# A change to a kernel

A Trainium2 kernel in Tile for eight cores. Each change is traced through the code before it is run; then its result is given, and at the end why.

## The inputs

From the reference program:

~~~python
D_MODEL = 1024
BATCH = 1
SEQ = 256
DEPTH = 2
CHUNK = 64
Q_BLOCK = 128
SSD_HEADS = 16
SSD_HEAD_DIM = 64
SSD_INNER = SSD_HEADS * SSD_HEAD_DIM
SSD_GROUPS = 2
SSD_STATE = 128
SSD_CONV = 4
SSD_CONV_DIM = SSD_INNER + 2 * SSD_GROUPS * SSD_STATE
SB_HEADS = 8
SB_HEAD_DIM = 64
SB_WIDTH = SB_HEADS * SB_HEAD_DIM
MLA_HEADS = 8
MLA_Q_RANK = 256
MLA_KV_RANK = 128
MLA_NOPE = 64
MLA_ROPE = 32
MLA_V = 64
ROPE_THETA = 10000.0
FOX_HEADS = 8
FOX_HEAD_DIM = 64
FOX_WIDTH = FOX_HEADS * FOX_HEAD_DIM
EVEN_IN = SSD_INNER + SSD_CONV_DIM + SSD_HEADS + 3 * SB_WIDTH
EVEN_OUT = SSD_INNER + SB_WIDTH
ODD_IN = MLA_Q_RANK + MLA_KV_RANK + MLA_ROPE + 3 * FOX_WIDTH + FOX_HEADS
ODD_OUT = MLA_HEADS * MLA_V + FOX_WIDTH
MOE_GROUPS = 4
MOE_EXPERTS_PER_GROUP = 4
MOE_EXPERTS = MOE_GROUPS * MOE_EXPERTS_PER_GROUP
MOE_TOP_K = 2
MOE_FF = 256
DEEPNORM_ALPHA = (2.0 * DEPTH) ** 0.25
DEEPNORM_BETA = (8.0 * DEPTH) ** -0.25
LN_EPS = 1e-5
RMS_EPS = 1e-6
N_EVEN = (DEPTH + 1) // 2
~~~

## The kernel

This version passes the check below.

~~~python
import math
import ml_dtypes
import numpy as np
from concourse import mybir, bass
AF = mybir.ActivationFunctionType
ALU = mybir.AluOpType
AX = mybir.AxisListType
BF = mybir.dt.bfloat16
F32 = mybir.dt.float32
RG = [list(range(8))]
NEG = -1.0e30
ALPHA = 4.0 ** 0.25
DBG = None
def input_shard_spec():
    c = ("core_a", "core_b", "hbm")
    return {
        "moe_w_gate": (None, c, None, None),
        "moe_w_up": (None, c, None, None),
        "moe_w_down": (None, c, None, None),
        "od_w_q_up": (None, None, c),
        "od_w_kv_up": (None, None, c),
    }
def _consts():
    sel = np.zeros((8, 61, 16), np.float32)
    for r in range(8):
        for ct, j in enumerate((r, 8 + r // 4, 10 + r // 4)):
            for k in range(4):
                sel[r, k * 12 + j, ct * 5 + k] = 1.0
            sel[r, 48 + j, ct * 5 + 4] = 1.0
        sel[r, 60, 15] = 1.0
    selg = np.zeros((8, 16, 2, 128), np.float32)
    for r in range(8):
        selg[r, 2 * r, 0] = selg[r, 2 * r + 1, 1] = 1.0
    inv = 10000.0 ** (-(np.arange(0, 32, 2, dtype=np.float32) / 32.0))
    ang = np.arange(256, dtype=np.float32)[None, :] * inv[:, None].astype(np.float32)
    cos, sin = np.cos(ang), np.sin(ang)
    rope = np.concatenate([cos, cos, -sin, sin], 0)
    return sel.astype(ml_dtypes.bfloat16), selg.astype(ml_dtypes.bfloat16), rope.astype(np.float32)
def kernel(tc, ins, outs):
    nc = tc.nc
    V, S, G, T = nc.vector, nc.scalar, nc.gpsimd, nc.tensor
    out = outs[0]
    sel_np, selg_np, rope_np = _consts()
    MSC = 1.0 / math.sqrt(96.0)
    d_sel, d_selg = nc.inline_tensor(sel_np, name="cst_s"), nc.inline_tensor(selg_np, name="cst_g")
    d_rope = nc.inline_tensor(rope_np, name="cst_r")
    ET = mybir.EngineType
    NOSYNC = mybir.DependencyInfo(mybir.DependencyClass.NoSync, mybir.DependencyReason.DATA)
    SYNC = mybir.DependencyInfo(mybir.DependencyClass.Sync, mybir.DependencyReason.DATA)
    def dep(a, b, info=NOSYNC):
        tc.add_manual_dep(a.ins, b.ins.name, info, reason="order")
    phase = {"pre": None, "acts": []}
    def act_set(name):
        p = S.preload_act_table_set(name)
        for a in phase["acts"]:
            dep(p, a)
        phase["pre"], phase["acts"] = p, []
    def A(o, i, func, **kw):
        r = S.activation(o, i, func, **kw)
        if phase["pre"] is not None:
            dep(r, phase["pre"])
        phase["acts"].append(r)
        return r
    opened = {}
    def mm(o, l, r, start, stop):
        q0, n = o.base_partition(), o.shape[0]
        quads = range(q0 // 32, (q0 + n + 31) // 32)
        have = opened.setdefault(o.name, {})
        first = [q for q in quads if q not in have]
        assert not first or len(first) == len(quads)
        i = T.matmul(o, lhsT=l, rhs=r, start=bool(first), stop=stop, skip_group_check=True)
        for q in quads:
            if first:
                have[q] = i
            else:
                dep(i, have[q])
        return i
    with tc.sbuf_pool(name="sb", bufs=1) as pool, tc.sbuf_pool(name="rot", bufs=2) as rot, tc.psum_pool(name="ps", bufs=7) as psp, tc.psum_pool(name="pw", bufs=1) as pwp, tc.manual_schedule(engines={ET.PE, ET.SP}):
        cnt = [0]
        def sb(shape, dt=BF, name=None):
            cnt[0] += 1
            return pool.tile(shape, dt, name=f"{name or 't'}_{cnt[0]}")
        def tmp(shape, dt, tag):
            cnt[0] += 1
            return rot.tile(shape, dt, name=f"{tag}_{cnt[0]}", tag=tag)
        def ps(shape=(128, 512), dt=F32):
            cnt[0] += 1
            return psp.tile(list(shape), dt, name=f"p_{cnt[0]}", tag="bank")
        wt = sb([128, 512], BF, "wt")
        V.memset(wt[:], 0.0)
        pwt = pwp.tile([128, 512], F32, name="pwt")
        def warm(n):
            for _ in range(n):
                T.matmul(pwt[:], lhsT=wt[:, 0:128], rhs=wt[:], start=True, stop=True, skip_group_check=True)
        warm(6)
        act_set("natural_log_exp_and_others")
        x = ins["x"][0]
        zer = sb([128, 128], BF, "zer")
        G.memset(zer[:], 0.0)
        one_b = sb([128, 128], BF, "one_b")
        G.memset(one_b[:], 1.0)
        def mask(o, src, cmp, fill, sgn):
            G.affine_select(out=o, in_=src, pattern=[[sgn, 128]], compare_op=cmp, fill=fill, base=0, channel_multiplier=-sgn)
        cb = sb([128, 768], BF, "cb")
        ident, neg_strict, neg_causal, neg_causal_r = (cb[:, 128 * i_:128 * i_ + 128] for i_ in range(4))
        TRI = cb[:, 512:768]
        mask(ident, zer[:], ALU.not_equal, 1.0, 1)
        mask(neg_strict, zer[:], ALU.is_gt, NEG, 1)
        mask(TRI[:, 0:128], one_b[:], ALU.is_ge, 0.0, 1)
        G.memset(TRI[:, 128:256], 1.0)
        msk3 = sb([128, 384], BF, "msk3")
        G.tensor_copy(msk3[:, 0:256], TRI)
        G.tensor_copy(msk3[:, 256:384], TRI[:, 0:128])
        NTRI = sb([128, 256], BF, "NTRI")
        G.memset(NTRI[:, 128:256], -1.0)
        mask(NTRI[:, 0:128], NTRI[:, 128:256], ALU.is_ge, 0.0, -1)
        mask(neg_causal_r, zer[:], ALU.is_ge, NEG, -1)
        sel2 = sb([128, 64], F32, "sel2")
        for q_ in range(2):
            for c_ in range(2):
                b_ = 64 + 32 * q_
                G.tensor_copy(sel2[b_:b_ + 32, 32 * c_:32 * c_ + 32], ident[b_:b_ + 32, b_:b_ + 32])
        neg_chunk_r = sb([128, 128], BF, "ncr")
        G.memset(neg_chunk_r[:], 0.0)
        G.memset(neg_chunk_r[0:64, 64:128], NEG)
        xt = sb([128, 2, 1024], BF, "xt")
        nc.sync.dma_start(out=xt[:, 0], in_=x[0:128])
        nc.sync.dma_start(out=xt[:, 1], in_=x[128:256])
        pid = nc.sync.partition_id()
        W = ins["ev_w_in"][0].rearrange("(k p) f -> p k f", p=128)
        wtm = sb([128, 8, 66], BF, "wtm")
        wcv = pool.tile([128, 3, 8, 128], BF, name="wcv", tag="win")
        wqk = sb([128, 8, 128], BF, "wqk")
        wz = sb([128, 8, 128], BF, "wz")
        nc.sync.dma_start(out=wqk[:, :, 0:64], in_=W[:, :, bass.ds(pid * 64 + 2576, 64)])
        nc.sync.dma_start(out=wqk[:, :, 64:128], in_=W[:, :, bass.ds(pid * 64 + 3088, 64)])
        nc.sync.dma_start(out=wtm[:, :, 64:66], in_=W[:, :, bass.ds(pid * 2 + 2560, 2)])
        nc.sync.dma_start(out=wtm[:, :, 0:64], in_=W[:, :, bass.ds(pid * 64 + 3600, 64)])
        rowv = sb([1, 48], BF, "rowv")
        v1 = sb([61, 128], BF, "v1")
        selt = sb([61, 16], BF, "selt")
        nc.sync.dma_start(out=rowv[:, 0:2], in_=ins["ev_dt_bias"][0:1, bass.ds(pid * 2, 2)])
        nc.sync.dma_start(out=rowv[:, 2:4], in_=ins["ev_a_log"][0:1, bass.ds(pid * 2, 2)])
        nc.sync.dma_start(out=wcv[:, 0], in_=W[:, :, bass.ds(pid * 128 + 1024, 128)])
        nc.sync.dma_start(out=v1[0:48, :], in_=ins["ev_conv_w"][0].rearrange("k (j p) -> (k j) p", p=128))
        nc.sync.dma_start(out=v1[48:60, :], in_=ins["ev_conv_b"][0].rearrange("(j p) -> j p", p=128))
        grp = pid // 4
        nc.sync.dma_start(out=wcv[:, 1], in_=W[:, :, bass.ds(grp * 128 + 2048, 128)])
        nc.sync.dma_start(out=v1[60:61, :], in_=ins["ev_norm_g"][0:1, bass.ds(pid * 128, 128)])
        nc.sync.dma_start(out=selt[:], in_=d_sel[bass.ds(pid, 1)].rearrange("o k m -> (o k) m"))
        nc.sync.dma_start(out=rowv[:, 4:6], in_=ins["ev_d_skip"][0:1, bass.ds(pid * 2, 2)])
        nc.sync.dma_start(out=wcv[:, 2], in_=W[:, :, bass.ds(grp * 128 + 2304, 128)])
        nc.sync.dma_start(out=wz[:], in_=W[:, :, bass.ds(pid * 128, 128)])
        wo0y = pool.tile([128, 8, 1024], BF, name="wo0y", tag="wo")
        wo0s = sb([64, 8, 1024], BF, "wo0s")
        wr = sb([128, 2, 8, 20], BF, "wr")
        br = sb([1, 2, 20], BF, "br")
        mg, mu, md = [], [], []
        for l in range(2):
            mg.append(pool.tile([128, 2, 8, 256], BF, name=f"mg{l}", tag=f"mg{l}"))
            mu.append(pool.tile([128, 2, 8, 256], BF, name=f"mu{l}", tag=f"mu{l}"))
            md.append(pool.tile([128, 2, 2, 1024], BF, name=f"md{l}", tag=f"md{l}"))
        def load_wo0():
            wo = ins["ev_w_out"][0]
            nc.sync.dma_start(out=wo0s[:], in_=wo[1024:1536].rearrange("(k p) f -> p k f", p=64))
            load_wo0y(0)
        def load_wo0y(q):
            r0, r1 = ((0, 2), (2, 4), (4, 7), (7, 8))[q]
            return nc.sync.dma_start(out=wo0y[:, r0:r1], in_=ins["ev_w_out"][0][128 * r0:128 * r1].rearrange("(k p) f -> p k f", p=128))
        def load_router(l):
            r = [nc.sync.dma_start(out=wr[:, l, :, 0:4], in_=ins["moe_w_group"][l].rearrange("(k p) e -> p k e", p=128))]
            nc.sync.dma_start(out=wr[:, l, :, 4:20], in_=ins["moe_w_expert"][l].rearrange("(k p) e -> p k e", p=128))
            nc.sync.dma_start(out=br[:, l, 0:4], in_=ins["moe_b_group"][l:l + 1, :])
            nc.sync.dma_start(out=br[:, l, 4:20], in_=ins["moe_b_expert"][l:l + 1, :])
            return r
        def load_gu(l, es=(0, 1), part=0):
            r = []
            for e in es:
                if part in (0, 1):
                    r.append(nc.sync.dma_start(out=mg[l][:, e], in_=ins["moe_w_gate"][l, e].rearrange("(k p) f -> p k f", p=128)))
                if part in (0, 2):
                    r.append(nc.sync.dma_start(out=mu[l][:, e], in_=ins["moe_w_up"][l, e].rearrange("(k p) f -> p k f", p=128)))
            return r
        def load_md(l, es=(0, 1)):
            r = []
            for e in es:
                r.append(nc.sync.dma_start(out=md[l][:, e], in_=ins["moe_w_down"][l, e].rearrange("(k p) f -> p k f", p=128)))
            return r
        v2 = sb([67, 128], BF, "v2")
        selg = sb([16, 2, 128], BF, "selg")
        def late_loads(part):
            r = []
            for n, nm in enumerate(("ln1_g", "ln1_b", "ln2_g", "ln2_b")):
                if (n < 3) == (part == 1):
                    continue
                r.append(nc.sync.dma_start(out=v2[16 * n:16 * n + 16, :], in_=ins[nm][:, :].rearrange("l (k p) -> (l k) p", p=128)))
            if part == 0:
                return r
            r.append(nc.sync.dma_start(out=v2[64:66, :], in_=ins["od_q_norm_g"][0].rearrange("(k p) -> k p", p=128)))
            r.append(nc.sync.dma_start(out=v2[66:67, :], in_=ins["od_kv_norm_g"][0].rearrange("(k p) -> k p", p=128)))
            r.append(nc.sync.dma_start(out=selg[:], in_=d_selg[bass.ds(pid, 1)].rearrange("o e j m -> (o e) j m")))
            return r
        load_wo0()
        o1024 = sb([128, 128], BF, "o1024")
        G.memset(o1024[:], 1.0 / 1024)
        o256 = sb([128, 128], BF, "o256")
        G.memset(o256[:], 1.0 / 256)
        o128 = sb([128, 128], BF, "o128")
        G.memset(o128[:], 1.0 / 128)
        eps = sb([128, 2], F32, "eps")
        G.memset(eps[:, 0:1], 1e-5)
        G.memset(eps[:, 1:2], 1e-6)
        def dbg(name, ap):
            if DBG == name:
                t = sb(list(ap.shape), BF, "dbg")
                V.tensor_copy(t[:], ap)
                n = 1
                for s_ in ap.shape[1:]:
                    n *= s_
                o = out.tensor if False else out[0]
                nc.sync.dma_start(out=o.flatten()[0:ap.shape[0] * n].rearrange("(p f) -> p f", f=n), in_=t[:])
                return True
        xT = sb([128, 8, 256], BF, "xT")
        for a in range(2):
            for h in range(2):
                p = ps([128, 4, 128], BF)
                for k in range(4):
                    T.transpose(p[:, k, :], xt[:, a, (4 * h + k) * 128:(4 * h + k + 1) * 128], ident)
                if h == 0:
                    V.tensor_copy(xT[:, 0:4, a * 128:a * 128 + 128], p[:])
                else:
                    A(xT[:, 4:8, a * 128:a * 128 + 128], p[:], AF.Copy)
        if dbg("xT", xT[:].rearrange("p k t -> p (k t)")):
            return
        xo = sb([128, 8, 32], F32, "xo")
        G.tensor_copy(xo[:], xT[:, :, bass.ds(nc.gpsimd.partition_id() * 32, 32)])
        def bt(ap):
            return ap.unsqueeze(1).to_broadcast([128, 8, 32])
        def bt4(ap):
            return ap.unsqueeze(1).to_broadcast([128, 4, 32])
        def kk(tiles, k):
            return tiles[k // 4][:, k % 4, :]
        def bk(ap, n):
            return ap.unsqueeze(2).to_broadcast([128, n, 32])
        def v3(p, lo=0):
            return p[:, lo:lo + 256].rearrange("p (k t) -> p k t", t=32)
        pqk = ps()
        for k in range(8):
            mm(pqk[:, 0:256], wqk[:, k], xT[:, k], k == 0, k == 7)
        q0 = sb([64, 256], BF, "q0")
        V.tensor_scalar(q0[:], pqk[0:64, 0:256], 0.125, None, op0=ALU.mult)
        k0 = sb([64, 256], BF, "k0")
        A(k0[:], pqk[64:128, 0:256], AF.Copy)
        pvv = ps()
        for a in range(2):
            for k in range(8):
                mm(pvv[:, 66 * a:66 * a + 66], xT[:, k, a * 128:a * 128 + 128], wtm[:, k, :], k == 0, k == 7)
        pvv3 = pvv[:, 0:132].rearrange("p (a d) -> p a d", a=2)
        pv = ps()
        mm(pv[:, 16:20], one_b[0:1, :], rowv[:, 0:4], True, True)
        hvf = sb([128, 4], F32, "hvf")
        V.tensor_copy(hvf[:], pv[:, 16:20])
        def softplus_cols(xb, shape, name):
            m = sb(shape, F32, name + "m")
            V.tensor_scalar(m[:], xb, 40.0, None, op0=ALU.min)
            A(m[:], m[:], AF.Exp)
            l = sb(shape, F32, name + "l")
            A(l[:], m[:], AF.Ln, bias=1.0)
            o = sb(shape, F32, name + "o")
            V.tensor_tensor(o[:], l[:], xb, op=ALU.max)
            return o
        pcv = [ps() for _ in range(3)]
        pad = sb([128, 4, 259], BF, "pad")
        G.memset(pad[:, :, 0:3], 0.0)
        def proj(ct):
            for k in range(8):
                mm(pcv[ct][:, 0:256], wcv[:, ct, k], xT[:, k], k == 0, k == 7)
        def zlogits(p, last):
            mm(p[:, 0:256], k0[:, 0:128], q0[:], True, False)
            mm(p[:, 0:128], ident, neg_strict, False, last)
            mm(p[:, 256:384], k0[:, 128:256], q0[:, 128:256], True, False)
            mm(p[:, 256:384], ident, neg_strict, False, last)
        pz1 = ps()
        zlogits(pz1, True)
        proj(0)
        dtb = sb([128, 2, 2], F32, "dtb")
        V.tensor_tensor(dtb[:], pvv3[:, :, 64:66], hvf[:, 0:2].unsqueeze(1).to_broadcast([128, 2, 2]), op=ALU.add)
        ea = sb([128, 2], F32, "ea")
        A(ea[:], hvf[:, 2:4], AF.Exp)
        dt = softplus_cols(dtb[:], [128, 2, 2], "dt")
        da = sb([128, 2, 2], F32, "da")
        V.scalar_tensor_tensor(da[:], dt[:], -1.0, ea[:].unsqueeze(1).to_broadcast([128, 2, 2]), op0=ALU.mult, op1=ALU.mult)
        dah = sb([128, 2, 2, 2], BF, "dah")
        V.tensor_copy(dah[:, 0], da[:])
        V.tensor_tensor(dah[:, 1], da[:], dah[:, 0], op=ALU.subtract)
        zc = pool.tile([128, 384], F32, name="zc", tag="zc")
        V.tensor_scalar(zc[:], pz1[:, 0:384], 40.0, None, op0=ALU.min)
        A(zc[:], zc[:], AF.Exp)
        lz = pool.tile([128, 384], F32, name="lz", tag="lz")
        A(lz[:], zc[:], AF.Ln, bias=1.0)
        v0 = sb([128, 2, 64], BF, "v0")
        V.tensor_copy(v0[:], pvv3[:, :, 0:64])
        spz = sb([128, 384], F32, "spz")
        V.tensor_tensor(spz[:], lz[:], pz1[:, 0:384], op=ALU.max)
        sph_ = sb([128, 2, 384], BF, "sphl")
        A(sph_[:, 0], spz[:], AF.Copy)
        sphlo = V.tensor_tensor(sph_[:, 1], spz[:], sph_[:, 0], op=ALU.subtract)
        pac = ps()
        for hl in range(2):
            mm(pac[:, 0:2], TRI[:, 0:128], dah[:, hl, 0, :], hl == 0, hl == 1)
        for hl in range(2):
            mm(pac[:, 2:4], TRI[:, 128:256], dah[:, hl, 0, :], False, False)
            mm(pac[:, 2:4], TRI[:, 0:128], dah[:, hl, 1, :], False, hl == 1)
        nac = sb([128, 2, 2], F32, "nac")
        V.tensor_scalar(nac[:].rearrange("p a h -> p (a h)"), pac[:, 0:4], -1.0, None, op0=ALU.mult)
        L = sb([128, 2, 384], BF, "L")
        pl = ps()
        for h in range(2):
            for hl in range(2):
                dab = [dah[:, hl, a, h:h + 1].to_broadcast([128, 128]) for a in range(2)]
                mm(pl[:, 256 * h:256 * h + 256], dab[0], TRI, h + hl == 0, False)
                mm(pl[:, 256 * h + 128:256 * h + 256], dab[1], TRI[:, 0:128], False, hl == 1)
        mm(pv[:, 0:16], v1[:], selt[:], False, True)
        mm(pv[0:64, 20:21], one_b[0:1, 0:64], rowv[:, 4:5], False, True)
        mm(pv[64:128, 20:21], one_b[0:1, 0:64], rowv[:, 5:6], False, True)
        cvc = sb([128, 21], F32, "cvc")
        V.tensor_copy(cvc[:, 0:16], pv[:, 0:16])
        V.tensor_copy(cvc[:, 20:21], pv[:, 20:21])
        diag = sb([128, 12, 128], BF, "diag")
        for k in range(4):
            G.tensor_scalar(diag[:, 4 + k, :], ident, cvc[:, 5 + k:6 + k], None, op0=ALU.mult)
            A(diag[:, 8 + k, :], ident, AF.Copy, scale=cvc[:, 10 + k:11 + k])
        proj(1)
        pz2 = ps()
        zlogits(pz2, False)
        for hl in range(2):
            mm(pz2[:, 0:256], NTRI[:, 0:128], sph_[:, hl, 0:256], False, False)
            mm(pz2[:, 128:256], NTRI[:, 128:256], sph_[:, hl, 256:384], False, hl == 1)
            mm(pz2[:, 256:384], NTRI[:, 0:128], sph_[:, hl, 256:384], False, hl == 1)
        chain = [sphlo]
        def then(i):
            dep(i, chain[-1])
            chain.append(i)
        Ls = []
        for h in range(2):
            seg = pool.tile([128, 384], F32, name=f"seg{h}", tag=("zc", "lz")[h])
            then(V.tensor_scalar(seg[:, 0:256], pl[:, 256 * h:256 * h + 256], nac[:, 0, h:h + 1], 0.0, op0=ALU.add, op1=ALU.min))
            then(V.tensor_scalar(seg[:, 256:384], pl[:, 256 * h + 128:256 * h + 256], nac[:, 1, h:h + 1], 0.0, op0=ALU.add, op1=ALU.min))
            Ls.append(A(L[:, h], seg[:], AF.Exp))
        then(V.tensor_copy(pad[:, 1, 3:259], pcv[1][:, 0:256]))
        xcv = sb([128, 256], F32, "xcv")
        then(V.tensor_scalar(xcv[:], pcv[0][:, 0:256], cvc[:, 3:4], None, op0=ALU.mult))
        wsb = sb([128, 384], BF, "wsb")
        wsi = A(wsb[:], pz2[:, 0:384], AF.Exp)
        dep(wsi, Ls[1])
        proj(2)
        psb = ps()
        psi = mm(psb[0:64, 0:256], v0[:, 0, :], wsb[:, 0:256], True, False)
        mm(psb[0:64, 128:256], v0[:, 1, :], wsb[:, 256:384], False, True)
        sbo = sb([64, 256], BF, "sbo")
        for k in range(3):
            if k == 1:
                then(V.tensor_copy(pad[:, 2, 3:259], pcv[2][:, 0:256]))
                then(V.tensor_copy(sbo[:], psb[0:64, 0:256]))
            then(V.scalar_tensor_tensor(xcv[:, 3 - k:256], pcv[0][:, 0:253 + k], cvc[:, k:k + 1], xcv[:, 3 - k:256], op0=ALU.mult, op1=ALU.add))
        cvi = {}
        for ct in (1, 2):
            for k in range(4):
                cvi[ct] = mm(pcv[ct][:, 256:512], diag[:, ct * 4 + k, :], pad[:, ct, k:k + 256], k == 0, k == 3)
        dep(load_wo0y(1), cvi[1], SYNC)
        late_loads(0)
        if dbg("sbo", sbo[:]):
            return
        def bcast(o, i, pat, kind, **kw):
            with tc.collective(replica_groups=RG, shared_outs=[o], sems=1) as cc:
                inc = cc.remote_dma_broadcast_einops(o, i, remote_sem=cc.sems[0], **{kind: pat}, **kw)
                cc.wait_inc(cc.sems[0], 16, acquire=[o])
        def bcasts(oi, pat, kind):
            with tc.collective(replica_groups=RG, shared_outs=[o for o, _ in oi], sems=len(oi)) as cc:
                for j, (o, i) in enumerate(oi):
                    cc.remote_dma_broadcast_einops(o, i, remote_sem=cc.sems[j], **{kind: pat})
                for j, (o, i) in enumerate(oi):
                    cc.wait_inc(cc.sems[j], 16, acquire=[o])
        sr = sb([64, 8, 32], BF, "sr")
        bcast(sr[:], sbo[:], "R p (S t) -> S p R t", "rearrange")
        act_set("silu_and_others")
        BT = sb([128, 256], BF, "BT")
        o2 = A(BT[:], pcv[1][:, 256:512], AF.Silu, bias=cvc[:, 9:10])
        CT = sb([128, 256], BF, "CT")
        o3 = A(CT[:], pcv[2][:, 256:512], AF.Silu, bias=cvc[:, 14:15])
        dep(o3, o2)
        xsT = sb([128, 256], BF, "xsT")
        o1 = A(xsT[:], xcv[:], AF.Silu, bias=cvc[:, 4:5])
        dep(o1, o3)
        pcb = ps()
        dep(load_wo0y(2), mm(pcb[:, 0:256], BT[:, 0:128], CT[:], True, True), SYNC)
        late_loads(1)
        mm(pcb[:, 256:384], BT[:, 128:256], CT[:, 128:256], True, True)
        xsd = sb([128, 2, 128], BF, "xsd")
        pt = ps([128, 2, 128], BF)
        for a in range(2):
            T.transpose(pt[:, a, :], xsT[:, a * 128:a * 128 + 128], ident)
        cbm = sb([128, 384], BF, "cbm")
        V.tensor_tensor(cbm[:], pcb[:, 0:384], msk3[:], op=ALU.mult)
        for a in range(2):
            for h in range(2):
                xdi = A(xsd[:, a, 64 * h:64 * h + 64], pt[:, a, 64 * h:64 * h + 64], AF.Copy, scale=dt[:, a, h:h + 1])
        xsf = sb([128, 256], F32, "xsf")
        dep(A(xsf[:], xcv[:], AF.Silu, bias=cvc[:, 4:5]), xdi)
        pz = ps()
        for k in range(8):
            mm(pz[:, 0:256], wz[:, k], xT[:, k], k == 0, k == 7)
        sz = sb([128, 256], F32, "sz")
        A(sz[:], pz[:, 0:256], AF.Silu)
        def pos_half(h):
            for d in range(4 * h, 4 * h + 4):
                for r in range(8):
                    mm(pos[:, 32 * d:32 * d + 32], wo0s[:, r, d * 128:d * 128 + 128], sr[:, r, :], r == 0, r == 7)
        pos = ps()
        M = sb([128, 2, 384], BF, "M")
        py = ps()
        V.tensor_tensor(M[:], L[:], cbm[:].unsqueeze(1).to_broadcast([128, 2, 384]), op=ALU.mult)
        for h in range(2):
            mm(py[64 * h:64 * h + 64, 0:256], xsd[:, 0, 64 * h:64 * h + 64], M[:, h, 0:256], True, False)
            mm(py[64 * h:64 * h + 64, 128:256], xsd[:, 1, 64 * h:64 * h + 64], M[:, h, 256:384], False, True)
        pos_half(0)
        pos_half(1)
        y2 = sb([128, 256], F32, "y2")
        V.scalar_tensor_tensor(y2[:], xsf[:], cvc[:, 20:21], py[:, 0:256], op0=ALU.mult, op1=ALU.add)
        yz = sb([128, 256], F32, "yz")
        yzi = V.tensor_tensor(yz[:], y2[:], sz[:], op=ALU.mult)
        if dbg("yz", yz[:]):
            return
        y3 = sb([128, 3, 256], BF, "y3")
        A(y3[:, 2], yz[:], AF.Square)
        y3i = V.tensor_scalar(y3[:, 0], yz[:], cvc[:, 15:16], None, op0=ALU.mult)
        V.scalar_tensor_tensor(y3[:, 1], yz[:], cvc[:, 15:16], y3[:, 0], op0=ALU.mult, op1=ALU.subtract)
        act_set("natural_log_exp_and_others")
        yr = sb([128, 3, 8, 32], BF, "yr")
        bcast(yr[:], y3[:], "R p c (S t) -> S p c R t", "rearrange")
        dep(load_wo0y(3), y3i, SYNC)
        def layer_norm(pre, gcol, bcol, name, last=False, after=None, nw=5, pxf=False):
            p, pm_ = ps(), ps()
            for h in range(2):
                st = tmp([128, 4, 2, 32], BF, f"sq{h}")
                sqi = A(st[:, :, 1, :], pre[h][:], AF.Square)
                if after is not None:
                    dep(sqi, after)
                V.tensor_copy(st[:, :, 0, :], pre[h][:])
                for k in range(4):
                    mm(p[:, 0:64], o1024[:], st[:, k].rearrange("p c t -> p (c t)"), h + k == 0, h + k == 4)
                for k in range(4):
                    mm(pm_[:, 0:32], o1024[:], st[:, k, 0, :], h + k == 0, h + k == 4)
            warm(3 if last else nw)
            m2 = tmp([128, 32], F32, "m2")
            A(m2[:], p[:, 0:32], AF.Square)
            var = tmp([128, 32], F32, "var")
            vi = V.tensor_tensor(var[:], p[:, 32:64], m2[:], op=ALU.subtract)
            A(var[:], var[:], AF.Ln, bias=eps[:, 0:1])
            rs = tmp([128, 32], F32, "rs")
            A(rs[:], var[:], AF.Exp, scale=-0.5)
            u, u3, xb, xf = ([tmp([128, 4, 32], dt_, f"{nm}{h}") for h in range(2)] for nm, dt_ in (("u", F32), ("u3", F32), ("xb", BF), ("xf", F32)))
            gv = [bk(vec[:, gcol + 4 * h:gcol + 4 * h + 4], 4) for h in range(2)]
            bv = [bk(vec[:, bcol + 4 * h:bcol + 4 * h + 4], 4) for h in range(2)]
            ui = V.tensor_tensor(u[1][:], pre[1][:], bt4(pm_[:, 0:32]), op=ALU.subtract)
            dep(vi, ui)
            dep(V.tensor_tensor(u[0][:], pre[0][:], bt4(pm_[:, 0:32]), op=ALU.subtract), vi)
            G.tensor_tensor(u[1][:], u[1][:], gv[1], op=ALU.mult)
            V.tensor_tensor(u[0][:], u[0][:], gv[0], op=ALU.mult)
            prev = None
            for o_, i_, w_, op_ in [(u3[h], u[h], bt4(rs[:]), ALU.mult) for h in range(2)] + [(xb[h], u3[h], bv[h], ALU.add) for h in range(2)]:
                cur = V.tensor_tensor(o_[:], i_[:], w_, op=op_)
                if prev is not None:
                    dep(cur, prev)
                prev = cur
            if last:
                return None, xb
            for h in range(2):
                (G if pxf and h else V).tensor_tensor(xf[h][:], u3[h][:], bv[h], op=ALU.add)
            return xf, xb
        def lo_part(xf, xb):
            lo = [tmp([128, 4, 32], BF, f"lo{h}") for h in range(2)]
            for h in (1, 0):
                V.tensor_tensor(lo[h][:], xf[h][:], xb[h][:], op=ALU.subtract)
            return lo
        warm(5)
        t2 = sb([128, 8, 32], F32, "t2")
        V.scalar_tensor_tensor(t2[:], xo[:], ALPHA, v3(pos), op0=ALU.mult, op1=ALU.add)
        poh = [ps(), ps()]
        def outp(h, rs_, ds_=range(4)):
            first = None
            for d in ds_:
                for r in rs_:
                    i_ = mm(poh[h][:, 64 * d:64 * d + 64], wo0y[:, r, (4 * h + d) * 128:(4 * h + d) * 128 + 128], yr[:, 0:2, r, :], r == 0, r == 7)
                    first = first or i_
            return first
        arr = outp(0, range(7))
        for i_ in load_gu(0, (0,)) + load_router(0) + load_gu(0, (1,), 1):
            dep(i_, arr, SYNC)
        pss = ps()
        for r in range(8):
            mm(pss[:, 0:32], o1024[:], yr[:, 2, r, :], r == 0, r == 7)
        rr = sb([128, 32], F32, "rr")
        A(rr[:], pss[:, 0:32], AF.Ln, bias=eps[:, 1:2])
        rrs = sb([128, 32], F32, "rrs")
        A(rrs[:], rr[:], AF.Exp, scale=-0.5)
        outp(1, range(7), (0, 1))
        outp(0, (7,))
        outp(1, range(7), (2, 3))
        outp(1, (7,))
        pv2 = ps()
        mm(pv2[:, 0:67], v2[:], ident[0:67, 0:67], True, True)
        vec = sb([128, 67], F32, "vec")
        A(vec[:], pv2[:, 0:67], AF.Copy)
        warm(1)
        pre, t0, t1 = ([tmp([128, 4, 32], F32, f"{nm}{h}") for h in range(2)] for nm in ("pre", "t0", "t1"))
        po3 = [poh[h][:, 0:256].rearrange("p (d c t) -> p d c t", d=4, c=2) for h in range(2)]
        for h in range(2):
            t0i = A(t0[h][:], po3[h][:, :, 1, :], AF.Copy)
            V.tensor_tensor(t1[h][:], po3[h][:, :, 0, :], t0[h][:], op=ALU.add)
            V.tensor_tensor(t1[h][:], t1[h][:], bt4(rrs[:]), op=ALU.mult)
            V.tensor_tensor(pre[h][:], t1[h][:], t2[:, 4 * h:4 * h + 4], op=ALU.add)
        xf, xb = layer_norm(pre, 0, 16, "l1", after=t0i, nw=7)
        Wd = ins["od_w_in"][0].rearrange("(k p) f -> p k f", p=128)
        wsh = pool.tile([128, 8, 416], BF, name="wsh", tag="win")
        wfq = sb([128, 8, 128], BF, "wfq")
        wfv = sb([128, 8, 65], BF, "wfv")
        wqu = sb([128, 2, 128], BF, "wqu")
        wkv = sb([128, 128], BF, "wkv")
        fb = sb([1, 1], BF, "fb")
        rope = sb([128, 256], F32, "rope")
        ropo = sb([128, 32], F32, "ropo")
        G.memset(rope[0:64, :], 1.0)
        def load_od():
            r = [nc.sync.dma_start(out=wsh[:], in_=Wd[:, :, 0:416])]
            r.append(nc.sync.dma_start(out=wfq[:, :, 0:64], in_=Wd[:, :, bass.ds(pid * 64 + 416, 64)]))
            nc.sync.dma_start(out=wfq[:, :, 64:128], in_=Wd[:, :, bass.ds(pid * 64 + 928, 64)])
            nc.sync.dma_start(out=wfv[:, :, 0:64], in_=Wd[:, :, bass.ds(pid * 64 + 1440, 64)])
            nc.sync.dma_start(out=wfv[:, :, 64:65], in_=Wd[:, :, bass.ds(pid * 1 + 1952, 1)])
            nc.sync.dma_start(out=wqu[:, :, 0:96], in_=ins["od_w_q_up"][0].rearrange("(k p) f -> p k f", p=128))
            nc.sync.dma_start(out=wkv[:], in_=ins["od_w_kv_up"][0])
            nc.sync.dma_start(out=fb[:], in_=ins["od_f_bias"][0:1, bass.ds(pid, 1)])
            nc.sync.dma_start(out=rope[64:128, :], in_=d_rope[:, :])
            nc.sync.dma_start(out=ropo[64:128, :], in_=d_rope[:, bass.ds(pid * 32, 32)])
            return r
        wo1b = []
        def load_wo1(h):
            if not wo1b:
                wo1b.append(pool.tile([128, 8, 1024], BF, name="wo1", tag="wo"))
            wo = ins["od_w_out"][0]
            a, c = h // 2, h % 2
            return [nc.sync.dma_start(out=wo1b[0][64 * a:64 * a + 64, 4 * c:4 * c + 4], in_=wo[512 * a + 256 * c:512 * a + 256 * c + 256].rearrange("(k p) f -> p k f", p=64))]
        def moe(l, xf, xb):
            xr = [pool.tile([128, 8, 2, 32], BF, name=f"xr{l}{h}", tag=f"xr{h}") for h in range(4)]
            bcasts([(xr[h][:], xb[h // 2][:, 2 * (h % 2):2 * (h % 2) + 2, :]) for h in range(4)], "R p k t -> S p R k t", "repeat")
            lo = lo_part(xf, xb)
            pl = ps()
            mm(pl[0:32, 0:20], one_b[0:1, 0:32], br[:, l, :], True, False)
            for k in range(8):
                mm(pl[0:32, 0:20], kk(xb, k), wr[:, l, k, :], False, False)
            warm(2 - l)
            for k in range(8):
                rlast = mm(pl[0:32, 0:20], kk(lo, k), wr[:, l, k, :], False, k == 7)
            for i_ in load_gu(l, (1,), 2) + load_md(l, (0,)):
                dep(i_, rlast, SYNC)
            lg = pl
            sc = tmp([32, 16], F32, "sc")
            V.tensor_reduce(sc[:, 0:1], lg[0:32, 0:4], axis=AX.X, op=ALU.max)
            V.tensor_scalar(sc[:, 1:2], sc[:, 0:1], -1.0, None, op0=ALU.mult)
            ge = tmp([32, 4], F32, "ge")
            A(ge[:], lg[0:32, 0:4], AF.Exp, bias=sc[:, 1:2], accum_out=sc[:, 2:3])
            pen = tmp([32, 4], F32, "pen")
            V.tensor_scalar(pen[:], lg[0:32, 0:4], sc[:, 0:1], NEG, op0=ALU.is_lt, op1=ALU.mult)
            el = tmp([32, 4, 4], F32, "el")
            V.tensor_tensor(el[:], lg[0:32, 4:20].rearrange("p (g e) -> p g e", e=4), pen[:].unsqueeze(2).to_broadcast([32, 4, 4]), op=ALU.add)
            elf = el[:].rearrange("p g e -> p (g e)")
            V.max(sc[:, 8:16], elf)
            V.tensor_scalar(sc[:, 3:4], sc[:, 8:9], -1.0, None, op0=ALU.mult)
            ee = tmp([32, 16], F32, "ee")
            A(ee[:], elf, AF.Exp, bias=sc[:, 3:4])
            ew = tmp([32, 16], F32, "ew")
            V.scalar_tensor_tensor(ew[:], elf, sc[:, 9:10], ee[:], op0=ALU.is_ge, op1=ALU.mult, accum_out=sc[:, 4:5])
            V.tensor_tensor(sc[:, 5:6], sc[:, 4:5], sc[:, 2:3], op=ALU.mult)
            V.reciprocal(sc[:, 6:7], sc[:, 5:6])
            gt = tmp([32, 16], BF, "gt")
            V.tensor_scalar(gt[:], ew[:], sc[:, 6:7], None, op0=ALU.mult)
            act_set("silu_and_others")
            hid = tmp([128, 4, 256], BF, "hid")
            gb = tmp([128, 2, 256], BF, "gb")
            held = []
            for e in range(2):
                for f in range(2):
                    p = ps()
                    for h in range(4):
                        if e == 0 and f == 1 and h == 3:
                            pgt = ps([16, 32], BF)
                            pgi = T.transpose(pgt[:], gt[:], ident[0:32, 0:32])
                            for i_ in load_md(l, (1,)) + (load_od() if l == 0 else []):
                                dep(i_, pgi, SYNC)
                            gT = tmp([16, 32], BF, "gT")
                            V.tensor_copy(gT[:], pgt[:])
                            gr = tmp([16, 8, 32], BF, "gr")
                            bcast(gr[:], gT[:], "R e t -> S e R t", "repeat")
                        elif e == 1 and f == 0 and h == 2:
                            pgb = ps()
                            for j in range(2):
                                mm(pgb[:, 256 * j:256 * j + 256], selg[:, j, :], gr[:].rearrange("e r t -> e (r t)"), True, True)
                            A(gb[:].rearrange("p j t -> p (j t)"), pgb[:], AF.Copy)
                        for w_, o_ in ((mg, p[:, 0:256]), (mu, p[:, 256:512])):
                            for k in range(2):
                                mm(o_, w_[l][:, e, 2 * h + k, f * 128:f * 128 + 128], xr[h][:, :, k, :], h + k == 0, h + k == 4)
                    sg = pool.tile([128, 256], BF, name=f"sg{l}{e}{f}", tag=f"sg{e}{f}")
                    A(sg[:], p[:, 0:256], AF.Silu)
                    held.append((e, f, p, sg))
                    if e == 0:
                        continue
                    for ee_, ff, p_, sg_ in held:
                        s2 = tmp([128, 256], BF, "s2")
                        V.tensor_tensor(s2[:], p_[:, 256:512], gb[:, ee_, :], op=ALU.mult)
                        V.tensor_tensor(hid[:, 2 * ee_ + ff, :], sg_[:], s2[:], op=ALU.mult)
                    held = []
            yss, yys = [], []
            for hq in range(2):
                nb = 2 * hq + 2
                pp = [ps() for _ in range(nb)]
                def dst_(i):
                    return pp[i // 2][:, 256 * (i % 2):256 * (i % 2) + 256] if hq == 0 else pp[i][:, 0:256]
                for kf in ((0, 1, 2), (3,)) if hq == 0 else (range(4),):
                    for i in range(4):
                        d = hq * 4 + i
                        for f in kf:
                            mm(dst_(i), md[l][:, f // 2, f % 2, d * 128:d * 128 + 128], hid[:, f, :], f == 0, f == 3)
                for q in range(2):
                    qq = 2 * hq + q
                    w = (2, 2, 3, 1)[qq]
                    ys = pool.tile([128, 8, w, 32], BF, name=f"ys{l}{qq}", tag=f"ys{qq}")
                    yy = pool.tile([128, 8, w, 32], BF, name=f"yy{l}{qq}", tag=f"yy{qq}")
                    if hq == 0:
                        dst = ys[:].rearrange("p s d t -> p d s t")
                        src = pp[q][:].rearrange("p (d s t) -> p d s t", d=2, t=32)
                        if q == 0:
                            V.tensor_copy(dst, src)
                        else:
                            A(dst, src, AF.Copy)
                    else:
                        for d2 in range(w):
                            src = pp[3 * q + d2][:, 0:256].rearrange("p (s t) -> p s t", t=32)
                            if (q + d2) % 2 == 0:
                                V.tensor_copy(ys[:, :, d2, :], src)
                            else:
                                A(ys[:, :, d2, :], src, AF.Copy)
                    yss.append(ys)
                    yys.append(yy)
            bcasts([(yys[q][:], yss[q][:]) for q in range(4)], "R p S d t -> S p R d t", "rearrange")
            act_set("natural_log_exp_and_others")
            pre = []
            for h in range(2):
                pm = ps()
                warm(h)
                for q in range(2):
                    c0, c1 = ((0, 64), (64, 128), (0, 96), (96, 128))[2 * h + q]
                    for r in range(8):
                        yin = mm(pm[:, c0:c1], ident, yys[2 * h + q][:, r].rearrange("p d t -> p (d t)"), r == 0, r == 7)
                        if l + h + q + r == 0:
                            for i_ in load_wo1(0) + load_wo1(1):
                                dep(i_, yin, SYNC)
                pre.append(tmp([128, 4, 32], F32, f"pre{h}"))
                V.scalar_tensor_tensor(pre[h][:], xf[h][:], ALPHA, pm[:, 0:128].rearrange("p (k t) -> p k t", t=32), op0=ALU.mult, op1=ALU.add)
            warm(1)
            return layer_norm(pre, 32 + 8 * l, 48 + 8 * l, f"l2{l}", last=l == 1, pxf=l == 0)
        xf, xb = moe(0, xf, xb)
        wkp = sb([128, 8, 128], BF, "wkp")
        for q_ in range(2):
            G.tensor_copy(wkp[:, :, 64 * q_:64 * q_ + 32], wsh[:, :, 384:416])
            G.tensor_copy(wkp[:, :, 64 * q_ + 32:64 * q_ + 48], wsh[:, :, 400:416])
            G.tensor_copy(wkp[:, :, 64 * q_ + 48:64 * q_ + 64], wsh[:, :, 384:400])
        G.tensor_copy(wqu[:, :, 96:112], wqu[:, :, 80:96])
        G.tensor_copy(wqu[:, :, 112:128], wqu[:, :, 64:80])
        xrs = [sb([128, 4, 8, 32], BF, f"xq{h}") for h in range(2)]
        bcasts([(xrs[h][:], xb[h][:]) for h in range(2)], "R p k t -> S p k R t", "repeat")
        def xrk(k):
            return xrs[k // 4][:, k % 4]
        xlo = lo_part(xf, xb)
        pc = ps()
        pkp = ps()
        for xp in (xb, xlo):
            for c in range(3):
                for k in range(8):
                    mm(pc[:, 32 * c:32 * c + 32], wsh[:, k, c * 128:c * 128 + 128], kk(xp, k), False, xp is xlo and k == 7)
        for xp in (xb, xlo):
            for k in range(8):
                mm(pkp[:, 0:32], wkp[:, k, :], kk(xp, k), False, xp is xlo and k == 7)
        sqc = sb([128, 96], BF, "sqc")
        A(sqc[:], pc[:, 0:96], AF.Square)
        ka = sb([128, 32], F32, "ka")
        V.tensor_tensor(ka[64:128], pkp[64:128, 0:32], ropo[64:128], op=ALU.mult)
        pcg = sb([128, 3, 32], F32, "pcg")
        for c in range(3):
            V.tensor_scalar(pcg[:, c, :], pc[:, 32 * c:32 * c + 32], vec[:, 64 + c:65 + c], None, op0=ALU.mult)
        pst = ps()
        for c in range(2):
            mm(pst[:, 32 * c:32 * c + 32], o256[:], sqc[:, 0:32], c == 0, False)
            mm(pst[:, 32 * c:32 * c + 32], o256[:], sqc[:, 32:64], False, True)
        mm(pst[:, 64:96], o128[:], sqc[:, 64:96], True, True)
        pfm = ps()
        def fm_half(a, ks=range(8)):
            for k in ks:
                mm(pfm[:, 65 * a:65 * a + 65], xrk(k)[:, 4 * a:4 * a + 4, :].rearrange("p r t -> p (r t)"), wfv[:, k, :], k == 0, k == 7)
            if ks[-1] == 7:
                mm(pfm[:, 65 * a + 64:65 * a + 65], one_b[0:1, :], fb[:], False, True)
        mm(pkp[64:128, 128:160], sel2[64:128, :], ka[64:128, :], False, True)
        fm_half(0)
        rl = sb([128, 96], F32, "rl")
        A(rl[:], pst[:, 0:96], AF.Ln, bias=eps[:, 1:2])
        rq = sb([128, 96], F32, "rq")
        A(rq[:], rl[:], AF.Exp, scale=-0.5)
        fm_half(1)
        pfq = ps()
        for k in range(8):
            gate4 = mm(pfq[:, 0:256], wfq[:, k], xrk(k).rearrange("p r t -> p (r t)"), k == 0, k == 7)
            if k == 2:
                for i_ in load_wo1(2) + load_wo1(3) + load_gu(1, (0,)):
                    dep(i_, gate4, SYNC)
        cn = sb([128, 3, 32], F32, "cn")
        cs = [sb([128, 4, 32], BF, "cs") for _ in range(2)]
        for h in range(2):
            G.memset(cs[h][0:64, 3, :], 0.0)
        cki = V.tensor_copy(cs[0][64:128, 3, :], pkp[64:128, 128:160])
        csi = V.tensor_tensor(cs[0][:, 0:3], pcg[:], rq[:].rearrange("p (c t) -> p c t", t=32), op=ALU.mult)
        dep(csi, cki)
        cni = V.tensor_tensor(cn[:], pcg[:], rq[:].rearrange("p (c t) -> p c t", t=32), op=ALU.mult)
        dep(cni, csi)
        V.tensor_tensor(cs[1][64:128, 3, :], pkp[64:128, 128:160], cs[0][64:128, 3, :], op=ALU.subtract)
        V.tensor_tensor(cs[1][:, 0:3], cn[:], cs[0][:, 0:3], op=ALU.subtract)
        cr = [sb([128, 4, 8, 32], BF, "cr") for _ in range(2)]
        bcasts([(cr[h][:], cs[h][:]) for h in range(2)], "R p c t -> S p c R t", "repeat")
        def crv(h, c):
            return cr[h][:, c].rearrange("p r t -> p (r t)")
        fx = sb([128, 2, 1], F32, "fx")
        fm3 = pfm[:, 0:130].rearrange("p (a d) -> p a d", d=65)
        V.tensor_scalar(fx[:], fm3[:, :, 64:65], -1.0, None, op0=ALU.mult)
        sp = softplus_cols(fx[:], [128, 2, 1], "fsp")
        sph = sb([128, 2, 2, 1], BF, "sph")
        V.tensor_copy(sph[:, 0], sp[:])
        V.tensor_tensor(sph[:, 1], sp[:], sph[:, 0], op=ALU.subtract)
        fk = sb([64, 256], BF, "fk")
        A(fk[:], pfq[64:128, 0:256], AF.Copy)
        fq = sb([64, 256], BF, "fq")
        V.tensor_scalar(fq[:], pfq[0:64, 0:256], 0.125, None, op0=ALU.mult)
        fv = sb([128, 2, 64], BF, "fv")
        V.tensor_copy(fv[:], fm3[:, :, 0:64])
        pat = ps()
        eni = {}
        def attention(q, k, v, negr, half, fcum=None):
            pr = ps()
            if fcum is not None:
                for hl in range(2):
                    spb = [fcum[:, hl, a, 0:1].to_broadcast([128, 128]) for a in range(2)]
                    mm(pr[:, 0:128], spb[0], TRI[:, 0:128], False, False)
                    mm(pr[:, 128:384], spb[0], TRI, False, False)
                    mm(pr[:, 256:384], spb[1], TRI[:, 0:128], False, False)
                yield
            mm(pr[:, 0:128], q[:, 0:128], k[:, 0:128], True, False)
            mm(pr[:, 128:384], q[:, 128:256], k[:], True, False)
            mm(pr[:, 0:128], ident, negr, False, True)
            mm(pr[:, 256:384], ident, negr, False, True)
            mx = tmp([128, 2], F32, "mx")
            V.tensor_reduce(mx[:, 1:2], pr[:, 128:384], axis=AX.X, op=ALU.max, negate=True)
            V.tensor_reduce(mx[:, 0:1], pr[:, 0:128], axis=AX.X, op=ALU.max, negate=True)
            yield
            e = tmp([128, 384], BF, "e")
            sm = tmp([128, 2], F32, "sm")
            ei = A(e[:, 128:384], pr[:, 128:384], AF.Exp, bias=mx[:, 1:2], accum_out=sm[:, 1:2])
            A(e[:, 0:128], pr[:, 0:128], AF.Exp, bias=mx[:, 0:1], accum_out=sm[:, 0:1])
            if fcum is not None:
                dep(ei, mki)
            rc = tmp([128, 2], F32, "rc")
            V.reciprocal(rc[:], sm[:])
            en = tmp([128, 384], BF, "en")
            eni[half] = V.tensor_scalar(en[:, 128:384], e[:, 128:384], rc[:, 1:2], None, op0=ALU.mult)
            if fcum is None:
                A(en[:, 0:128], e[:, 0:128], AF.Copy, scale=rc[:, 0:1])
            else:
                V.tensor_scalar(en[:, 0:128], e[:, 0:128], rc[:, 0:1], None, op0=ALU.mult)
            yield
            pt_ = ps([128, 384], BF)
            for b_ in range(3):
                T.transpose(pt_[:, 128 * b_:128 * b_ + 128], en[:, 128 * b_:128 * b_ + 128], ident)
            et = tmp([128, 384], BF, "et")
            eti = V.tensor_copy(et[:], pt_[:])
            if half == 1:
                dep(eti, eni[0])
            yield
            o = pat[64 * half:64 * half + 64]
            mm(o[:, 0:256], v[:, 0, :], et[:, 0:256], True, False)
            mm(o[:, 128:256], v[:, 1, :], et[:, 256:384], False, True)
            yield
        fox = attention(fq, fk, fv, neg_causal_r, 1, sph)
        pk, pq, pv_ = ps(), ps(), ps()
        for h in range(2):
            mm(pk[0:64, 0:256], wkv[:, 0:64], crv(h, 2), h == 0, h == 1)
            for c in range(2):
                mm(pq[:, 0:256], wqu[:, c, :], crv(h, c), False, c + h == 2)
            if h == 0:
                next(fox)
                for a in range(2):
                    mm(pv_[:, 64 * a:64 * a + 64], crv(0, 2)[:, 128 * a:128 * a + 128], wkv[:, 64:128], True, True)
        mq = sb([128, 256], F32, "mq")
        mk = sb([128, 256], F32, "mk")
        mki = A(mk[0:64], pk[0:64, 0:256], AF.Copy)
        G.tensor_tensor(mk[64:128], crv(0, 3)[64:128], crv(1, 3)[64:128], op=ALU.add)
        mqi = V.scalar_tensor_tensor(mq[:], pq[:, 0:256], MSC, rope[:], op0=ALU.mult, op1=ALU.mult)
        mv = sb([128, 2, 64], BF, "mv")
        next(fox)
        mla = attention(mq, mk, mv, neg_chunk_r, 0)
        next(mla)
        A(mv[:].rearrange("p a d -> p (a d)"), pv_[:, 0:128], AF.Copy)
        next(fox)
        warm(5)
        next(mla)
        next(fox)
        warm(1)
        next(mla)
        next(fox)
        next(mla)
        warm(4)
        ao = sb([128, 256], BF, "ao")
        V.tensor_copy(ao[:], pat[:, 0:256])
        if dbg("ao", ao[:]):
            return
        aor = sb([128, 8, 32], BF, "aor")
        bcast(aor[:], ao[:], "R p (S t) -> S p R t", "rearrange")
        wo1 = wo1b[0]
        pre = []
        for h in range(2):
            po = ps()
            for d in range(4):
                for r in range(8):
                    arr = mm(po[:, 32 * d:32 * d + 32], wo1[:, r, (4 * h + d) * 128:(4 * h + d) * 128 + 128], aor[:, r, :], r == 0, r == 7)
                    if h + d + r == 0:
                        for i_ in load_router(1) + load_gu(1, (1,), 1):
                            dep(i_, arr, SYNC)
            pre.append(tmp([128, 4, 32], F32, f"pre{h}"))
            V.scalar_tensor_tensor(pre[h][:], xf[h][:], ALPHA, po[:, 0:128].rearrange("p (k t) -> p k t", t=32), op0=ALU.mult, op1=ALU.add)
        xf, xb = layer_norm(pre, 8, 24, "l3", nw=7)
        xf, xb = moe(1, xf, xb)
        ots = []
        for h in range(2):
            po = ps([32, 4, 128], BF)
            for k in range(4):
                T.transpose(po[:, k, :], xb[h][:, k, :], ident)
            ots.append(sb([32, 512], BF, "ot"))
            if h == 0:
                V.tensor_copy(ots[0][:], po[:].rearrange("p k d -> p (k d)"))
            else:
                A(ots[1][:], po[:].rearrange("p k d -> p (k d)"), AF.Copy)
        orr = [pool.tile([32, 8, 256], BF, name=f"orr{q}", tag=("wo", "mg0", "mu0", "md0")[q]) for q in range(4)]
        bcasts([(orr[q][:], ots[q // 2][:, 256 * (q % 2):256 * (q % 2) + 256]) for q in range(4)], "R p f -> S p R f", "repeat")
        for q in range(4):
            nc.sync.dma_start(out=out[0][:, 256 * q:256 * q + 256].rearrange("(r t) f -> t r f", t=32), in_=orr[q][:])
~~~

## The check

Each version is built for the chip and then run in the instruction-level simulator with its race detector on. The run must end, and the outputs must be finite and agree with the reference within bounds. A version can fail by a data race, a semaphore race, a deadlock, NaN or inf, wrong values, a read of memory that it has not written, or a refusal by the build. The simulator fills memory that was never written with NaN and refuses most reads of bytes that still belong to an earlier tile. Tile gives a tile its slot at its first write; tiles of one tag take their slots in the order in which the code first writes them, while other ready work may be reordered; a deadlock over slots is found when the kernel is built. The race detector takes semaphore waits and drains, with what follows from them, as order. Queue order serves between TensorE's matmuls and transposes, except in the row-tile case below; on another engine it does not order a compute instruction's write after an earlier compute instruction's read, whatever the distance. It also counts as data races, when nothing orders them, two engines on one PSUM bank and 32-partition quadrant, reads included; two matmuls from different row tiles of one tiling mode into one bank and quadrant; and two Pool instructions in which different Q7 cores both read or both write the same 16 partitions, the cores being counted from each operand's start partition. A wait on an engine's compute instruction covers its earlier compute instructions. Most reads of SBUF or PSUM bytes last written under another tensor's name are refused, padding included.

## Change 1, to the kernel above

~~~diff
--- before.py
+++ after.py
@@ -2,6 +2,8 @@
 import ml_dtypes
 import numpy as np
 from concourse import mybir, bass
+from concourse.libnrt import PhysicalAddress
+from concourse.replica_groups import get_dma_mask_from_physical, logical_to_physical_core_id
 AF = mybir.ActivationFunctionType
 ALU = mybir.AluOpType
 AX = mybir.AxisListType
@@ -92,6 +94,8 @@
         def warm(n):
             for _ in range(n):
                 T.matmul(pwt[:], lhsT=wt[:, 0:128], rhs=wt[:], start=True, stop=True, skip_group_check=True)
+        orr = [sb([128, 2, 512], BF, "orr") for _ in range(2)]
+        V.memset(orr[0][:], 0.0)
         warm(6)
         act_set("natural_log_exp_and_others")
         x = ins["x"][0]
@@ -220,6 +224,7 @@
                 o = out.tensor if False else out[0]
                 nc.sync.dma_start(out=o.flatten()[0:ap.shape[0] * n].rearrange("(p f) -> p f", f=n), in_=t[:])
                 return True
+        G.memset(orr[1][:], 0.0)
         xT = sb([128, 8, 256], BF, "xT")
         for a in range(2):
             for h in range(2):
@@ -313,7 +318,7 @@
             mm(pac[:, 2:4], TRI[:, 0:128], dah[:, hl, 1, :], False, hl == 1)
         nac = sb([128, 2, 2], F32, "nac")
         V.tensor_scalar(nac[:].rearrange("p a h -> p (a h)"), pac[:, 0:4], -1.0, None, op0=ALU.mult)
-        L = sb([128, 2, 384], BF, "L")
+        L = pool.tile([128, 2, 384], BF, name="L", tag="xq0")
         pl = ps()
         for h in range(2):
             for hl in range(2):
@@ -417,7 +422,7 @@
                 for r in range(8):
                     mm(pos[:, 32 * d:32 * d + 32], wo0s[:, r, d * 128:d * 128 + 128], sr[:, r, :], r == 0, r == 7)
         pos = ps()
-        M = sb([128, 2, 384], BF, "M")
+        M = pool.tile([128, 2, 384], BF, name="M", tag="xq1")
         py = ps()
         V.tensor_tensor(M[:], L[:], cbm[:].unsqueeze(1).to_broadcast([128, 2, 384]), op=ALU.mult)
         for h in range(2):
@@ -517,9 +522,11 @@
         po3 = [poh[h][:, 0:256].rearrange("p (d c t) -> p d c t", d=4, c=2) for h in range(2)]
         for h in range(2):
             t0i = A(t0[h][:], po3[h][:, :, 1, :], AF.Copy)
-            V.tensor_tensor(t1[h][:], po3[h][:, :, 0, :], t0[h][:], op=ALU.add)
+            t1i = V.tensor_tensor(t1[h][:], po3[h][:, :, 0, :], t0[h][:], op=ALU.add)
+            if h == 1:
+                dep(prei, t1i)
             V.tensor_tensor(t1[h][:], t1[h][:], bt4(rrs[:]), op=ALU.mult)
-            V.tensor_tensor(pre[h][:], t1[h][:], t2[:, 4 * h:4 * h + 4], op=ALU.add)
+            prei = V.tensor_tensor(pre[h][:], t1[h][:], t2[:, 4 * h:4 * h + 4], op=ALU.add)
         xf, xb = layer_norm(pre, 0, 16, "l1", after=t0i, nw=7)
         Wd = ins["od_w_in"][0].rearrange("(k p) f -> p k f", p=128)
         wsh = pool.tile([128, 8, 416], BF, name="wsh", tag="win")
@@ -676,7 +683,7 @@
             G.tensor_copy(wkp[:, :, 64 * q_ + 48:64 * q_ + 64], wsh[:, :, 384:400])
         G.tensor_copy(wqu[:, :, 96:112], wqu[:, :, 80:96])
         G.tensor_copy(wqu[:, :, 112:128], wqu[:, :, 64:80])
-        xrs = [sb([128, 4, 8, 32], BF, f"xq{h}") for h in range(2)]
+        xrs = [pool.tile([128, 4, 8, 32], BF, name=f"xq{h}", tag=f"xq{h}") for h in range(2)]
         bcasts([(xrs[h][:], xb[h][:]) for h in range(2)], "R p k t -> S p k R t", "repeat")
         def xrk(k):
             return xrs[k // 4][:, k % 4]
@@ -854,7 +861,18 @@
                 V.tensor_copy(ots[0][:], po[:].rearrange("p k d -> p (k d)"))
             else:
                 A(ots[1][:], po[:].rearrange("p k d -> p (k d)"), AF.Copy)
-        orr = [pool.tile([32, 8, 256], BF, name=f"orr{q}", tag=("wo", "mg0", "mu0", "md0")[q]) for q in range(4)]
-        bcasts([(orr[q][:], ots[q // 2][:, 256 * (q % 2):256 * (q % 2) + 256]) for q in range(4)], "R p f -> S p R f", "repeat")
-        for q in range(4):
-            nc.sync.dma_start(out=out[0][:, 256 * q:256 * q + 256].rearrange("(r t) f -> t r f", t=32), in_=orr[q][:])
+        with tc.collective(replica_groups=RG, shared_outs=[orr[h][:] for h in range(2)], sems=2) as cc:
+            for arm in tc.SwitchCoreId([ET.Pool], n=256):
+                r = arm.logical % 8
+                root = logical_to_physical_core_id(arm.logical - r, arm.node_id_4, trn_type="TRN2")
+                to = PhysicalAddress.from_phys(root, node_id=arm.node_id_4)
+                free = get_dma_mask_from_physical(arm.pa.phys, root)
+                legal = [e for e in range(16) if free >> e & 1][:8]
+                mask = sum(1 << e for e in legal)
+                for h in range(2):
+                    cc.remote_dma(orr[h][32 * (r % 4):32 * (r % 4) + 32, r // 4, :], ots[h][:], remote_sem=cc.sems[h], pid=to.pnc, routing_id=to.rid, dma_engine_mask=mask)
+                if r == 0:
+                    for h in range(2):
+                        cc.wait_inc(cc.sems[h], 8 * len(legal), acquire=[orr[h][:]])
+        for h in range(2):
+            nc.sync.dma_start(out=out[0][:, 512 * h:512 * h + 512].rearrange("(a p) f -> p a f", a=2), in_=orr[h][:])
~~~

### Trace

1. Hunks in order.
   - Imports: `PhysicalAddress`, `get_dma_mask_from_physical` and `logical_to_physical_core_id`.
   - `orr` becomes two tiles [128, 2, 512] BF. `orr[0]` is zeroed on Vector at the top, `orr[1]` on Pool before `xT`.
   - `L` moves to tag `xq0` and `M` to tag `xq1`. The two `xrs` tiles take the same tags.
   - In the first residual sum, `prei` of h=0 gets a NoSync edge to `t1i` of h=1.
   - The final four-way broadcast becomes a `SwitchCoreId` on Pool. Each core sends its `ots` to one root with two semaphores, only r == 0 waits, and two output DMAs replace four.

2. Is there space? Old `orr` cost nothing, because it lay in `wo`, `mg0`, `mu0` and `md0`. New `orr` costs 2 × 2 × 512 × 2 = 4096 bytes per partition. Sharing saves 1536 for `L` and 1536 for `M`, since the `xq` slots are 2048 each. Net growth is 1024. The total in bytes, padded to 32:
   - Constants through `ncr` 4864, `xt` 4096, `wtm` 1056, `win` 6656, `wqk` and `wz` 4096, `rowv`/`v1`/`selt` 384: 21152.
   - `wo` 16384, `wo0s` 16384, `wr` and `br` 736, six expert tiles 49152, `v2`/`selg`/means/`eps` 1568: 105376.
   - `xT` through `v0`, with `zc`, `lz`, `spz`, `sphl` and `nac`: 120288.
   - `cvc` through `vec`, without `L` and `M`: 137824.
   - Odd-layer weights and rope 5056, `xr` 4096, `sg` 2048, `ys` and `yy` 8192, `wkp` 2048, `xq` 4096: 163360.
   - The rest through `ots`: 176640. `orr` 4096: 180736.
   - The `rot` pool is 15488 per buffer, twice: 30976.

   The sum is 211712. The Trainium skill's SBUF page puts usable space at about 208 KiB, which is 212992. About 1280 bytes remain; with either tag left unshared the total would be 213248. It fits narrowly.

3. Can the shared tags block or mix bytes? `L` is first written by `Ls.append(A(L[:, h], seg[:], AF.Exp))`, long before `xrs[0]`. Its only reader is `V.tensor_tensor(M[:], L[:], ...)`. `M` is read by the four `py` matmuls. Both end in the first layer, while `xrs` is written by `bcasts` after `moe(0, ...)`. First-write order is L then xq0, M then xq1, so no slot cycle arises.
   Stale bytes: `xrs[h]` has 4 × 8 × 32 elements, and the broadcast writes eight sources of 4 × 32, all 2048 bytes. Nothing named `L` or `M` is left under a read. Remote writers are covered by `shared_outs=[o for o, _ in oi]`, which holds this core's slot release in the collective.

4. Does the edge close a cycle? `dep(a, b)` makes a follow b, as in `dep(r, phase["pre"])`. At h=0 `prei` is set and the branch is skipped. At h=1, `dep(prei, t1i)` puts pre[0] after t1[1]'s first add. That add needs `poh[1]` and `t0[1]`, neither of which needs pre[0]; tags `t10`, `t11`, `pre0` and `pre1` are separate. `prei` is reassigned only afterwards. No cycle.

5. Are the early memsets legal and ordered? Vector and Pool may write bf16 in SBUF. `orr[0]` covers 128 × 1024 elements, and so does `orr[1]`. They are the first writes, so the later collective and output DMAs find fully written tiles. Both tiles are in `shared_outs`, so remote bytes follow the local memset by way of the ready signal. Pool's memset of `orr[1]` touches no tile of its Pool neighbours.

6. Do the destination indices hold? `orr[h][32 * (r % 4):..., r // 4, :]` is [32, 512], the same as `ots[h][:]`.
   - r = 0: partitions 0–31, slot a = 0.
   - r = 3: partitions 96–127, a = 0.
   - r = 4: partitions 0–31, a = 1.
   - r = 7: partitions 96–127, a = 1.

   The eight blocks are disjoint and fill both tiles. The store uses `"(a p) f -> p a f", a=2`, so the row is 128a + p. Core 5, token t, gives 128 + 32 + t = 160 + t = 32·5 + t, matching `xo` taken at partition_id × 32. Columns 512h match `ots[h]`, whose four transposes cover k = 4h..4h+3. The partition step lies in dim 0 only, as the DMA page requires. The values at the root are right.

7. Do the semaphore counts meet? Each sender issues one transfer per h on eight masked engines. Eight senders give 8 × 8 = 64 at the root, and the wait is `8 * len(legal)` = 64 if every sender finds eight. The old broadcasts wait for 16 from eight senders, two per sender, consistent with sixteen engines divided over eight destinations and one increment per engine. Thirty-two partitions divide over eight engines as four each.
   Semaphore h receives only h's sends, so no increment of the other half can satisfy a wait; the DMA page's warning about partial counts is met by waiting for the full sum. A sender with fewer than eight free engines would leave the wait short. What the mask function returns is not printed, but `[:8]` makes every richer case equal.

8. What do cores 1 to 7 do? They send, skip `cc.wait_inc`, and then run the same output DMA. They are not targets, since `root` is `arm.logical - r`. Their `orr` holds the memset zeros: finite, written under the same name, no remote writer. Their `out` is therefore all zeros, where the old code gave every core the full result. Whether the comparison takes the root's output or each core's is not in the printed lines. If each core's copy counts, the values are wrong.

9. Is the root's output DMA ordered after arrival? `acquire=[orr[h][:]]` ties the tile to the wait, which is inside the Pool arm. The SP store reads the same tile and so follows the switch. The removed `bcasts` took its four waits and its four tiles along; nothing later refers to them. `ots` is not rewritten after the sends.

10. Weighing. Space, tags, edge, indices and counts close. The riskiest new access is the store from `orr` after eight remote writers, closed by `cc.wait_inc(cc.sems[h], 8 * len(legal), acquire=[orr[h][:]])`. The remaining risk is the zero output of seven cores, which would give wrong values, and behind it an unequal engine count, which would hang. The zeros are laid down explicitly and the root gathers the whole result, so the forecast is a pass, with wrong values as the main alternative.

Verdict before the run: it passes the check (chance of passing: 66 in 100).

### Result

The version passed the check.

## Why change 1 passed

A near version read memory that it had not written, or went out of bounds:

~~~text
concourse.bass_interp.WorkerFailure: Worker process crashed during simulation: 4 (exit code 1), 5 (exit code 1)
Worker 4 raised RuntimeError: Attempt to read data for sbuf tensor orr0_1771 (id: 261) accessed memory that's potentially conflicting with
- mg0_179 (line 162, id: 26)
(The other workers' errors are in this exception's `raised`, and on stderr.)
~~~

From that version to this one:

~~~diff
--- before.py
+++ after.py
@@ -95,4 +95,6 @@
             for _ in range(n):
                 T.matmul(pwt[:], lhsT=wt[:, 0:128], rhs=wt[:], start=True, stop=True, skip_group_check=True)
+        orr = [sb([128, 2, 512], BF, "orr") for _ in range(2)]
+        V.memset(orr[0][:], 0.0)
         warm(6)
         act_set("natural_log_exp_and_others")
@@ -223,4 +225,5 @@
                 nc.sync.dma_start(out=o.flatten()[0:ap.shape[0] * n].rearrange("(p f) -> p f", f=n), in_=t[:])
                 return True
+        G.memset(orr[1][:], 0.0)
         xT = sb([128, 8, 256], BF, "xT")
         for a in range(2):
@@ -316,5 +319,5 @@
         nac = sb([128, 2, 2], F32, "nac")
         V.tensor_scalar(nac[:].rearrange("p a h -> p (a h)"), pac[:, 0:4], -1.0, None, op0=ALU.mult)
-        L = sb([128, 2, 384], BF, "L")
+        L = pool.tile([128, 2, 384], BF, name="L", tag="xq0")
         pl = ps()
         for h in range(2):
@@ -420,5 +423,5 @@
                     mm(pos[:, 32 * d:32 * d + 32], wo0s[:, r, d * 128:d * 128 + 128], sr[:, r, :], r == 0, r == 7)
         pos = ps()
-        M = sb([128, 2, 384], BF, "M")
+        M = pool.tile([128, 2, 384], BF, name="M", tag="xq1")
         py = ps()
         V.tensor_tensor(M[:], L[:], cbm[:].unsqueeze(1).to_broadcast([128, 2, 384]), op=ALU.mult)
@@ -681,5 +684,5 @@
         G.tensor_copy(wqu[:, :, 96:112], wqu[:, :, 80:96])
         G.tensor_copy(wqu[:, :, 112:128], wqu[:, :, 64:80])
-        xrs = [sb([128, 4, 8, 32], BF, f"xq{h}") for h in range(2)]
+        xrs = [pool.tile([128, 4, 8, 32], BF, name=f"xq{h}", tag=f"xq{h}") for h in range(2)]
         bcasts([(xrs[h][:], xb[h][:]) for h in range(2)], "R p k t -> S p k R t", "repeat")
         def xrk(k):
@@ -859,5 +862,4 @@
             else:
                 A(ots[1][:], po[:].rearrange("p k d -> p (k d)"), AF.Copy)
-        orr = [pool.tile([32, 8, 512], BF, name=f"orr{h}", tag=("mg0", "mu0")[h]) for h in range(2)]
         with tc.collective(replica_groups=RG, shared_outs=[orr[h][:] for h in range(2)], sems=2) as cc:
             for arm in tc.SwitchCoreId([ET.Pool], n=256):
@@ -869,8 +871,8 @@
                 mask = sum(1 << e for e in legal)
                 for h in range(2):
-                    cc.remote_dma(orr[h][:, r, :], ots[h][:], remote_sem=cc.sems[h], pid=to.pnc, routing_id=to.rid, dma_engine_mask=mask)
+                    cc.remote_dma(orr[h][32 * (r % 4):32 * (r % 4) + 32, r // 4, :], ots[h][:], remote_sem=cc.sems[h], pid=to.pnc, routing_id=to.rid, dma_engine_mask=mask)
                 if r == 0:
                     for h in range(2):
                         cc.wait_inc(cc.sems[h], 8 * len(legal), acquire=[orr[h][:]])
         for h in range(2):
-            nc.sync.dma_start(out=out[0][:, 512 * h:512 * h + 512].rearrange("(r t) f -> t r f", t=32), in_=orr[h][:])
+            nc.sync.dma_start(out=out[0][:, 512 * h:512 * h + 512].rearrange("(a p) f -> p a f", a=2), in_=orr[h][:])
~~~

The easiest place to break is the final store on the seven cores that receive nothing. `root` is `arm.logical - r`, so only the core with r == 0 is sent any bytes, yet every core runs the store `in_=orr[h][:]`. On the others the bytes must already have been written under the name `orr`. `V.memset(orr[0][:], 0.0)` and `G.memset(orr[1][:], 0.0)` do that over all of both tiles.

The near version gave `orr` the tags `("mg0", "mu0")[h]` and had no memset. Workers 4 and 5 stopped, worker 4 on a read of `orr0_1771` conflicting with `mg0_179`: bytes last written as layer 0's gate weights. The message names no instruction, but the store is the only printed line that reads `orr`. The check's statement decides: most reads of bytes last written under another tensor's name are refused. In the kernel above, the broadcasts wrote `orr` on every core.

The early memsets need slots of their own, 4096 bytes for the two. Sharing `xq0` and `xq1` with `L` and `M` saves 3072, leaving about 1,100 of about 212,800.

On the root the store waits for `8 * len(legal)` per half, 64 if eight engines are legal, because `acquire=[orr[h][:]]` covers it; the declaration itself executes nothing. Before the join the other arms are padded to that count, so their stores do not hang.

On a chip. No chip run of this version is shown, and a pass in the simulator leaves that open.

The trace in hindsight. The forecast was right. Steps 5 and 8 decided it: both tiles are fully written under their own name, so the non-root store reads zeros. Step 2's sums recount exactly, to 211712. Step 9 is false in "the wait, which is inside the Pool arm": `cc.wait_inc` executes nothing there; the store itself waits for the count. Step 8's cores that "skip `cc.wait_inc`" are padded to the root's total at the join, which the trace never said. The result settles that zeros on seven cores are accepted and that the announced counts were met; what the unprinted mask function returns stays unseen. Step 10 named the root's store as riskiest, whereas the near version failed on cores 3 and 4.

To carry over. When an all-core broadcast becomes a gather to one core, find what writes the receive tile on the cores that receive nothing but still read it, and whether that write is under the tile's own name. Then add up in bytes the slot it needs.
